# Pool-engine ordering around the gather and scatter-add of the expert loop

A Trainium2 kernel in raw Bass, reviewed for correctness before it was run.

## The reference

~~~python
import math
import jax
import jax.numpy as jnp
from jax import lax
import numpy as np
D_MODEL = 1024
BATCH = 1
SEQ = 1024
DEPTH = 1
GRID_W = 64
CTX_LEN = 256
HY_WIDTH = 512
HY_ORDER = 2
HY_COLS = (HY_ORDER + 1) * HY_WIDTH
S5_WIDTH = 512
S5_GROUP = 16
S5_GROUPS = S5_WIDTH // S5_GROUP
S5_STATE = 64
MIX_WIDTH = HY_WIDTH + S5_WIDTH
IN_COLS = HY_COLS + S5_WIDTH
SHORT_CONV = 3
POS_EMB_DIM = 33
FILTER_WIDTH = 64
FILTER_OUT = HY_ORDER * 2 * HY_WIDTH
DECAY_FAST = 0.3
DECAY_SLOW = 1.5
DECAY_TARGET = 1e-2
N_EXPERTS = 16
EXPERT_FF = 2816
CAPACITY_FACTOR = 2
N_MOD = 6
NORM_EPS = 1e-6
kernel_name = "hybrid_hyena_s5_ec_dit_block"
def rmsnorm(x, g):
    xf = x.astype(jnp.float32)
    y = xf * lax.rsqrt(jnp.mean(xf * xf, axis=-1, keepdims=True) + NORM_EPS)
    return (y * g.astype(jnp.float32)).astype(x.dtype)
def adaln(cond, w, b):
    return jnp.split(jax.nn.silu(cond) @ w + b, N_MOD, axis=-1)
def modulate(h, shift, scale):
    return h * (1.0 + scale[:, None]) + shift[:, None]
def short_conv_rows(z, rows, w, b):
    bsz, length, ch = z.shape
    zr = z.reshape(bsz, rows, length // rows, ch)
    p = jnp.pad(zr, ((0, 0), (0, 0), (1, 1), (0, 0)))
    y = p[:, :, :-2] * w[0] + p[:, :, 1:-1] * w[1] + p[:, :, 2:] * w[2] + b
    return y.reshape(bsz, length, ch)
def hyena_filter_spectra(length, w1, b1, freq, w2, b2, w3, b3):
    f32 = jnp.float32
    w1, b1, freq, w2, b2, w3, b3 = [a.astype(f32) for a in (w1, b1, freq, w2, b2, w3, b3)]
    t = jnp.linspace(0.0, 1.0, length, dtype=f32)[:, None]
    bands = (POS_EMB_DIM - 1) // 2
    omega = 2.0 * math.pi * jnp.arange(length, dtype=f32)[:, None] / length
    f = jnp.linspace(1e-4, bands - 1, bands, dtype=f32)[None, :]
    feats = jnp.concatenate([t, jnp.cos(f * omega), -jnp.sin(f * omega)], axis=-1)
    h = jnp.sin(freq[0] * (feats @ w1 + b1))
    h = jnp.sin(freq[1] * (h @ w2 + b2))
    h = (h @ w3 + b3).reshape(length, HY_ORDER, 2, HY_WIDTH)
    deltas = jnp.abs(jnp.linspace(math.log(DECAY_TARGET) / DECAY_FAST,
                                  math.log(DECAY_TARGET) / DECAY_SLOW, HY_WIDTH, dtype=f32))
    h = h * jnp.exp(-t * deltas)[:, None, None, :]
    fwd, bwd = h[:, :, 0], h[:, :, 1]
    k = jnp.concatenate([fwd, jnp.zeros((1,) + fwd.shape[1:], f32), bwd[:0:-1]], axis=0)
    k = k / jnp.sum(jnp.abs(k), axis=0, keepdims=True)
    return jnp.fft.rfft(k, axis=0)
def long_conv(u, kf, bias):
    length = u.shape[1]
    uf = jnp.fft.rfft(u, n=2 * length, axis=1)
    y = jnp.fft.irfft(uf * kf[None], n=2 * length, axis=1)[:, :length]
    return y + u * bias.astype(jnp.float32)
def hyena_branch(z, rows, conv_w, conv_b, filt, hy_bias):
    length = z.shape[1]
    z = short_conv_rows(z, rows, conv_w, conv_b).astype(jnp.float32)
    v, x1, x2 = jnp.split(z, 3, axis=-1)
    kf = hyena_filter_spectra(length, *filt)
    y = x1 * long_conv(v, kf[:, 0], hy_bias[0])
    return x2 * long_conv(y, kf[:, 1], hy_bias[1])
def _diag_binop(e1, e2):
    a1, b1 = e1
    a2, b2 = e2
    return a1 * a2, a2 * b1 + b2
def s5_discretize(lam_re, lam_im, log_step, b_re, b_im):
    f32 = jnp.float32
    lam = lax.complex(lam_re.astype(f32), lam_im.astype(f32))
    lam_bar = jnp.exp(lam * jnp.exp(log_step.astype(f32))[:, None])
    b_bar = ((lam_bar - 1.0) / lam)[..., None] * lax.complex(b_re.astype(f32), b_im.astype(f32))
    return lam_bar, b_bar
def s5_scan(u_tm, lam_bar, b_bar, init, reverse):
    bu = jnp.einsum('lbgh,gph->lbgp', u_tm.astype(jnp.complex64), b_bar)
    edge = bu.shape[0] - 1 if reverse else 0
    bu = bu.at[edge].add(lam_bar * init)
    a = jnp.broadcast_to(lam_bar[None, None], (bu.shape[0], 1) + lam_bar.shape)
    _, states = lax.associative_scan(_diag_binop, (a, bu), reverse=reverse, axis=0)
    return states
def s5_states(u, lam_re, lam_im, log_step, b_re, b_im, init_f, init_b):
    bsz, length, _ = u.shape
    u_tm = jnp.transpose(u.reshape(bsz, length, S5_GROUPS, S5_GROUP), (1, 0, 2, 3))
    lam_f, bb_f = s5_discretize(lam_re[0], lam_im[0], log_step[0], b_re[0], b_im[0])
    lam_b, bb_b = s5_discretize(lam_re[1], lam_im[1], log_step[1], b_re[1], b_im[1])
    st_f = s5_scan(u_tm, lam_f, bb_f, init_f, False)
    st_b = s5_scan(u_tm, lam_b, bb_b, init_b, True)
    return st_f, st_b
def s5_readout(u, st_f, st_b, c_re, c_im, d, glu_w, glu_b):
    f32 = jnp.float32
    bsz, length, _ = u.shape
    c_f = lax.complex(c_re[0].astype(f32), c_im[0].astype(f32))
    c_b = lax.complex(c_re[1].astype(f32), c_im[1].astype(f32))
    y = jnp.real(jnp.einsum('lbgp,ghp->blgh', st_f, c_f) + jnp.einsum('lbgp,ghp->blgh', st_b, c_b))
    y = y.reshape(bsz, length, S5_WIDTH) + d.astype(f32) * u
    y = jax.nn.gelu(y)
    return y * jax.nn.sigmoid(y @ glu_w.astype(f32) + glu_b.astype(f32))
def expert_choice_ffn(h, router_w, w_gate, w_up, w_down):
    n, dm = h.shape[1], h.shape[2]
    cap = CAPACITY_FACTOR * n // N_EXPERTS
    aff = jax.nn.softmax(jnp.einsum('bnd,de->bne', h, router_w).astype(jnp.float32), axis=-1)
    gates, idx = lax.top_k(jnp.swapaxes(aff, 1, 2), cap)
    xg = jax.vmap(lambda hb, ib: hb[ib])(h, idx)
    def expert(args):
        xe, wg, wu, wd = args
        return (jax.nn.silu(xe @ wg) * (xe @ wu)) @ wd
    ye = lax.map(expert, (jnp.swapaxes(xg, 0, 1), w_gate, w_up, w_down))
    ye = jnp.swapaxes(ye, 0, 1) * gates[..., None].astype(h.dtype)
    return jax.vmap(lambda ib, yb: jnp.zeros((n, dm), yb.dtype).at[ib.reshape(-1)].add(yb.reshape(-1, dm)))(idx, ye)
def setup_inputs(seed: int = 0) -> dict:
    key = jax.random.key(seed)
    ks = iter(jax.random.split(key, 40))
    f32 = jnp.float32
    def nrm(shape, scale):
        return scale * jax.random.normal(next(ks), shape, f32)
    D, L = D_MODEL, DEPTH
    G, P, H = S5_GROUPS, S5_STATE, S5_GROUP
    return {
        "x": nrm((BATCH, SEQ, D), 1.0),
        "c": nrm((BATCH, D), 1.0),
        "ctx": nrm((BATCH, CTX_LEN, D), 1.0),
        "c_ctx": nrm((D,), 1.0),
        "mod_w": nrm((L, D, N_MOD * D), D ** -0.5),
        "mod_b": nrm((L, N_MOD * D), 0.01),
        "norm1_g": 1.0 + nrm((L, D), 0.02),
        "norm2_g": 1.0 + nrm((L, D), 0.02),
        "w_in": nrm((L, D, IN_COLS), D ** -0.5),
        "w_out": nrm((L, MIX_WIDTH, D), MIX_WIDTH ** -0.5),
        "conv_w": nrm((L, SHORT_CONV, HY_COLS), SHORT_CONV ** -0.5),
        "conv_b": nrm((L, HY_COLS), 0.01),
        "hy_w1": nrm((L, POS_EMB_DIM, FILTER_WIDTH), POS_EMB_DIM ** -0.5),
        "hy_b1": nrm((L, FILTER_WIDTH), 0.1),
        "hy_freq": 1.0 + nrm((L, 2, FILTER_WIDTH), 0.02),
        "hy_w2": nrm((L, FILTER_WIDTH, FILTER_WIDTH), FILTER_WIDTH ** -0.5),
        "hy_b2": nrm((L, FILTER_WIDTH), 0.1),
        "hy_w3": nrm((L, FILTER_WIDTH, FILTER_OUT), FILTER_WIDTH ** -0.5),
        "hy_b3": nrm((L, FILTER_OUT), 0.01),
        "hy_bias": nrm((L, HY_ORDER, HY_WIDTH), 1.0),
        "s5_lam_re": -0.5 + nrm((L, 2, G, P), 0.01),
        "s5_lam_im": math.pi * jnp.arange(P, dtype=f32) + nrm((L, 2, G, P), 0.01),
        "s5_log_step": jax.random.uniform(next(ks), (L, 2, G), f32, math.log(1e-3), math.log(1e-1)),
        "s5_b_re": nrm((L, 2, G, P, H), (2.0 * H) ** -0.5),
        "s5_b_im": nrm((L, 2, G, P, H), (2.0 * H) ** -0.5),
        "s5_c_re": nrm((L, 2, G, H, P), (2.0 * P) ** -0.5),
        "s5_c_im": nrm((L, 2, G, H, P), (2.0 * P) ** -0.5),
        "s5_d": nrm((L, S5_WIDTH), 1.0),
        "s5_glu_w": nrm((L, S5_WIDTH, S5_WIDTH), S5_WIDTH ** -0.5),
        "s5_glu_b": nrm((L, S5_WIDTH), 0.01),
        "router_w": nrm((L, D, N_EXPERTS), D ** -0.5),
        "ex_w_gate": nrm((L, N_EXPERTS, D, EXPERT_FF), D ** -0.5),
        "ex_w_up": nrm((L, N_EXPERTS, D, EXPERT_FF), D ** -0.5),
        "ex_w_down": nrm((L, N_EXPERTS, EXPERT_FF, D), EXPERT_FF ** -0.5),
        "final_g": 1.0 + nrm((D,), 0.02),
    }
def reference(x, c, ctx, c_ctx, mod_w, mod_b, norm1_g, norm2_g, w_in, w_out, conv_w, conv_b,
              hy_w1, hy_b1, hy_freq, hy_w2, hy_b2, hy_w3, hy_b3, hy_bias,
              s5_lam_re, s5_lam_im, s5_log_step, s5_b_re, s5_b_im, s5_c_re, s5_c_im, s5_d,
              s5_glu_w, s5_glu_b, router_w, ex_w_gate, ex_w_up, ex_w_down, final_g):
    rows = x.shape[1] // GRID_W
    bsz = x.shape[0]
    for l in range(DEPTH):
        last = l == DEPTH - 1
        sh1, sc1, g1, sh2, sc2, g2 = adaln(c, mod_w[l], mod_b[l])
        csh1, csc1, cg1, csh2, csc2, cg2 = adaln(c_ctx[None], mod_w[l], mod_b[l])
        filt = (hy_w1[l], hy_b1[l], hy_freq[l], hy_w2[l], hy_b2[l], hy_w3[l], hy_b3[l])
        s5_par = (s5_lam_re[l], s5_lam_im[l], s5_log_step[l], s5_b_re[l], s5_b_im[l])
        s5_out = (s5_c_re[l], s5_c_im[l], s5_d[l], s5_glu_w[l], s5_glu_b[l])
        hc = modulate(rmsnorm(ctx, norm1_g[l]), csh1, csc1)
        u_c = (hc @ w_in[l][:, HY_COLS:]).astype(jnp.float32)
        zero = jnp.zeros((bsz, S5_GROUPS, S5_STATE), jnp.complex64)
        stc_f, stc_b = s5_states(u_c, *s5_par, zero, zero)
        init_f, init_b = stc_f[-1], stc_b[0]
        if not last:
            yc = jnp.concatenate([hyena_branch(hc @ w_in[l][:, :HY_COLS], 1, conv_w[l], conv_b[l], filt, hy_bias[l]),
                                  s5_readout(u_c, stc_f, stc_b, *s5_out)], axis=-1)
            ctx = ctx + cg1[:, None] * (yc.astype(ctx.dtype) @ w_out[l])
            hc2 = modulate(rmsnorm(ctx, norm2_g[l]), csh2, csc2)
            ctx = ctx + cg2[:, None] * expert_choice_ffn(hc2, router_w[l], ex_w_gate[l], ex_w_up[l], ex_w_down[l])
        h = modulate(rmsnorm(x, norm1_g[l]), sh1, sc1)
        z = h @ w_in[l]
        u = z[..., HY_COLS:].astype(jnp.float32)
        st_f, st_b = s5_states(u, *s5_par, init_f, init_b)
        y = jnp.concatenate([hyena_branch(z[..., :HY_COLS], rows, conv_w[l], conv_b[l], filt, hy_bias[l]),
                             s5_readout(u, st_f, st_b, *s5_out)], axis=-1)
        x = x + g1[:, None] * (y.astype(x.dtype) @ w_out[l])
        h2 = modulate(rmsnorm(x, norm2_g[l]), sh2, sc2)
        x = x + g2[:, None] * expert_choice_ffn(h2, router_w[l], ex_w_gate[l], ex_w_up[l], ex_w_down[l])
    return rmsnorm(x, final_g)
_drawn_inputs = setup_inputs
def setup_inputs(seed=0):
    import zlib
    import numpy as np
    out = dict(_drawn_inputs(seed))
    spreads = {}
    factors = {'ctx': 7.234,
     'c_ctx': 5.882,
     'norm2_g': 2.953,
     'conv_b': 3.532,
     'hy_freq': 7.3,
     'hy_b3': 4.465,
     's5_lam_re': 8.0,
     's5_log_step': 2.907,
     's5_b_re': 2.98,
     's5_b_im': 2.987,
     's5_c_re': 2.834,
     's5_glu_b': 8.0,
     'final_g': 2.841}
    for name, (base, spread) in spreads.items():
        noise = np.random.default_rng([zlib.crc32(name.encode()), seed]).standard_normal(out[name].shape)
        drawn = base * np.exp(spread * noise) if base else spread * noise
        out[name] = jnp.asarray(drawn.astype(out[name].dtype))
    for name, factor in factors.items():
        out[name] = (out[name] * factor).astype(out[name].dtype)
    return out
~~~

## The kernel before

This version passed the check below.

Parts that the change does not touch are left out, as marked.

~~~python
import math
from contextlib import ExitStack
import concourse.bass as bass
import numpy as np
from concourse import mybir
F32 = mybir.dt.float32
I32 = mybir.dt.int32
U32 = mybir.dt.uint32
ALU = mybir.AluOpType
ACT = mybir.ActivationFunctionType
AX = mybir.AxisListType
P = 128
D = 1024
SEQ = 1024
CTX = 256
TOK = CTX + SEQ
KD = D // P
GRID = 64
HY = 512
HQ = HY // P
S5W = 512
NG, NP, NH = 32, 64, 16
PAIRS = NG // 2
T = 8
CH = TOK // T
CCH = CTX // T
XCH = SEQ // T
EPS = 1e-6
NE, FF, CAP = 16, 2816, 128
HALF = SEQ // 2
FEATS, FW = 33, 64
ROUND = 12582912.0
TURN = 6.2831845
INV_TURN = 1.0 / (2.0 * math.pi)
NEXP = 2 * (T + 1)
ROWS = {"c": (0, 8), "c_ctx": (8, 8), "norm1": (16, 8), "conv": (24, 36), "conv_b": (60, 12),
        "d": (72, 4), "glu_b": (76, 4)}
NROWS = 80
def shape_constants():
# ... lines 40 to 64 left out
    out["steps"] = np.tile(steps.astype(np.float32), (P, 1))
    out["identity"] = np.eye(P, dtype=np.float32)
    return out
class Links:
    def __init__(self, eng, sem):
        self.eng, self.sem, self.n = eng, sem, 0
    def __call__(self, ins):
        self.n += 1
        ins.then_inc(self.sem, 1)
        self.eng.wait_ge(self.sem, self.n)
def bcast(ap, shape):
    return ap.unsqueeze(len(shape) - 1).to_broadcast(shape)
class Core:
    def __init__(self, nc, ctx, ins, consts, out):
        self.nc, self.ctx, self.i, self.c, self.out = nc, ctx, ins, consts, out
        self.arena = ctx.enter_context(nc.sbuf_tensor("arena", [P, 52224], F32))
        self.ps = ctx.enter_context(nc.psum_tensor("psum", [P, 8, 512], F32))
# ... lines 82 to 94 left out
        self.bc = at(176, 20).rearrange("p (b n) -> p b n", b=5)
        small = at(196, 8)
        self.cols = small[:, 0:NROWS]
        self.mod_cols = small[:, 80:112].rearrange("p (j w) -> p j w", w=2)
        self.ident = small[:, 128:256]
        self.ones = small[:, 256:384]
        self.rstd = small[:, 384:400]
        self.inv_col = small[:, 400:404]
        self.scale1 = small[:, 404:420].rearrange("p (w k) -> p w k", w=2)
        self.gate_t = small[:, 420:436]
        self.idx_t = small[:, 436:452].bitcast(I32)
        self.idx_now = small[:, 452:453].bitcast(U32)
        self.silu_c = small[:, 460:476]
        self.inv_row = small[:, 512:1024]
        self.small = small
        self.extra = small[:, 1024:2048]
        self.G1, self.A2, self.SH2, self.G2, self.FG = range(5)
        self.z_u = nc.dram_tensor("scratch_u", (S5W, T, CH), F32).ap()
        self.z_y = nc.dram_tensor("scratch_y", (S5W, T, XCH), F32).ap()
        self.h2 = nc.dram_tensor("scratch_h2", (SEQ, D), F32).ap()
        self.moe = nc.dram_tensor("scratch_moe", (SEQ, D), F32).ap()
        self.stage_sems = []
    def sem(self, name):
        self.stage_sems.append(self.nc.alloc_semaphore(name=name))
# ... lines 119 to 124 left out
def modulation(k):
# ... lines 126 to 131 left out
    norm2 = k.tmp[:, 3400:3400 + D]
    loaded, ready, turned, silu, wgot = k.sem("m_rows"), k.sem("m_const"), k.sem("m_turned"), k.sem("m_silu"), [k.sem(f"m_w{s}") for s in range(2)]
    bgot = [k.sem(f"m_b{s}") for s in range(2)]
    mm, ev, tr, rows_in, own, zeroed = k.sem("m_mm"), k.sem("m_ev"), k.sem("m_tr"), k.sem("m_bc"), k.sem("m_own"), k.sem("m_zero")
    NCH = 6 * D // 512
    with nc.Block() as block:
        @block.sync
        def _(sp):
# ... lines 140 to 150 left out
            for n in range(NCH):
# ... lines 152 to 155 left out
                sp.dma_start(bias[:, n % 2, :], k.i["mod_b"][0:1, n * 512:(n + 1) * 512].to_broadcast([P, 512])).then_inc(bgot[n % 2], 16)
        @block.gpsimd
        def _(pool):
            nc.gpsimd.memset(k.ones, 1.0).then_inc(ready, 1)
            nc.gpsimd.memset(k.spec, 0.0).then_inc(ready, 1)
            pool.dma_start(norm2, k.i["norm2_g"].to_broadcast([P, D])).then_inc(rows_in, 16)
            pool.dma_start(k.bc[:, k.FG, :], k.i["final_g"].rearrange("(a n) -> a n", a=1).to_broadcast([P, D])).then_inc(rows_in, 16)
            pool.wait_ge(ready, 2)
            pool.dma_start(k.moe.rearrange("(p r) n -> p (r n)", p=P), k.spec.rearrange("p a f c -> p (a f c)")).then_inc(zeroed, 16)
            pool.wait_ge(zeroed, 16)
        @block.tensor
        def _(pe):
            pe.wait_ge(loaded, 128)
            nc.tensor.transpose(ps[:, 7, 0:NROWS], rows, k.ident[0:NROWS, 0:NROWS]).then_inc(turned, 1)
            pe.wait_ge(silu, 1)
            for n in range(NCH):
                pe.wait_ge(wgot[n % 2], 16 * (n // 2 + 1))
# ... lines 173 to 187 left out
        def _(act):
            act.wait_ge(turned, 1)
            nc.scalar.activation(k.silu_c, ps[:, 7, 0:16], ACT.Silu).then_inc(silu, 1)
        @block.vector
        def _(dve):
            link = Links(dve, own)
            dve.wait_ge(turned, 1)
            dve.wait_ge(silu, 1)
            link(nc.vector.tensor_copy(k.cols, ps[:, 7, 0:NROWS]))
            for n in range(NCH):
# ... lines 198 to 214 left out
def projection(k):
    nc, ps = k.nc, k.ps
    NT = TOK // P
    xin = k.at(120, 12).rearrange("p (s n) -> p s n", s=3)
    xn = k.at(132, 8).rearrange("p (s n) -> p s n", s=2)
    sq = k.at(140, 4)
    got, ss, own_v, own_s, norm, tr, ev, tdone = k.sem("p_x"), k.sem("p_ss"), k.sem("p_dve"), k.sem("p_act"), k.sem("p_norm"), k.sem("p_tr"), k.sem("p_ev"), k.sem("p_sqrt")
    got3 = [k.sem(f"p_x{s}") for s in range(3)]
    with nc.Block() as block:
        @block.sync
# ... lines 225 to 273 left out
    ubuf = k.tmp[:, 0:2 * TOK].rearrange("p (s n) -> p s n", s=2)
    wgot = [k.sem(f"p_w{s}") for s in range(4)]
    mm, mid, conv, uout, own2 = k.sem("p_mm"), k.sem("p_mid"), k.sem("p_conv"), [k.sem(f"p_uout{s}") for s in range(2)], k.sem("p_own2")
    NCT = 16
    with nc.Block() as block:
# ... lines 279 to 315 left out
        def _(dve):
# ... lines 317 to 324 left out
            for q in range(HQ):
# ... lines 326 to 333 left out
                nc.vector.tensor_copy(o[:, :, CCH:CH], z).then_inc(conv, 1)
    tr, ev = k.sem("v_tr"), k.sem("v_ev")
    with nc.Block() as block:
        @block.tensor
# ... lines 338 to 355 left out
def filters(k, order):
# ... lines 357 to 373 left out
    ab = k.at(64, 8).rearrange("p (b w c) -> p b w c", b=2, w=2)
    absd = k.sem(tag + "abs")
    acc = k.extra[:, HY:2 * HY]
    loaded, mm, sv, own, kf, pss, sine = k.sem(tag + "load"), k.sem(tag + "mm"), k.sem(tag + "scale"), k.sem(tag + "own"), k.sem(tag + "k"), k.sem(tag + "norm"), k.sem(tag + "sine")
    hready = k.sem(tag + "h")
    wts = {"hy_w1": w1, "hy_w2": w2}
    with nc.Block() as block:
# ... lines 381 to 391 left out
        def _(pe):
# ... lines 393 to 413 left out
            last.then_inc(mm, 1)
        @block.gpsimd
        def _(pool):
            for j in range(8):
                pool.wait_ge(absd, j + 1)
                if j == 0:
                    nc.gpsimd.tensor_tensor(acc, ab[:, 0, 0, :], ab[:, 0, 1, :], ALU.add).then_inc(pss, 1)
                    pool.wait_ge(pss, 1)
                else:
                    for w in range(2):
                        nc.gpsimd.tensor_tensor(acc, acc, ab[:, j % 2, w, :], ALU.add).then_inc(pss, 1)
                        pool.wait_ge(pss, 2 * j + w)
        @block.scalar
        def _(act):
# ... lines 428 to 436 left out
        def _(dve):
# ... lines 438 to 465 left out
            nc.vector.reciprocal(k.inv_col, ps[:, 1, 0:HQ])
    ring = [k.sem(tag + f"ring{s}") for s in range(4)]
    mm2, cp, own2, done = k.sem(tag + "mm2"), k.sem(tag + "cp"), k.sem(tag + "own2"), k.sem(tag + "done")
    half = k.tmp[:, 0:4 * HY].rearrange("p (b w c) -> p b w c", b=2, w=2)
    with nc.Block() as block:
# ... lines 471 to 503 left out
def long_conv(k, order):
    nc, ps = k.nc, k.ps
    tag = f"l{order}_"
    g = k.greg.rearrange("p (a f c) -> p a f c", a=4, f=4)
    ring = [k.sem(tag + f"ring{s}") for s in range(4)]
    half = k.at(152, 8).rearrange("p (b w c) -> p b w c", b=2, w=2)
    u = k.at(160, 16).rearrange("p (w c) -> p w c", w=8)
    mm, cp, own, done, inv, fin = k.sem(tag + "mm"), k.sem(tag + "cp"), k.sem(tag + "own"), k.sem(tag + "done"), k.sem(tag + "inv"), k.sem(tag + "fin")
    with nc.Block() as block:
        @block.sync
# ... lines 514 to 589 left out
def s5(k):
    nc, ps = k.nc, k.ps
    NC = 2 * PAIRS
# ... lines 593 to 637 left out
    sb = [k.at(70 + 2 * i, 2).rearrange("p (c h) -> p c h", c=NC) for i in range(2)]
    loaded, turned, own, aready, adone, pz, spread, bdz = (k.sem("s_" + n) for n in ("load", "turned", "own", "aready", "adone", "pz", "spread", "bdz"))
    with nc.Block() as block:
        @block.sync
# ... lines 642 to 655 left out
        NL = (4 + 4 + 64) * 16
        @block.gpsimd
        def _(pool):
            nc.gpsimd.memset(bd, 0.0).then_inc(bdz, 1)
        @block.tensor
        def _(pe):
# ... lines 662 to 736 left out
def s5_half(k, hh, b):
# ... lines 738 to 741 left out
    S = lambda n: k.sem(tag + n)
# ... lines 743 to 746 left out
    def table(tt, link, out, cre, cim, first, sign, s0, s1):
        for d in range(2):
# ... lines 749 to 761 left out
            if sign < 0:
                link((nc.gpsimd if tt == nc.gpsimd.tensor_tensor else nc.vector).tensor_scalar(out[:, 1, d], out[:, 1, d], -1.0, None, ALU.mult))
    with nc.Block() as block:
        @block.sync
# ... lines 766 to 776 left out
        def _(dve):
            link = Links(dve, own)
            table(nc.vector.tensor_tensor, link, ep, bbar[:, 0], bbar[:, 1], (T + 2, 0), 1, t3, t4)
            nc.vector.tensor_copy(k.small[:, 476:477], k.small[:, 480:481]) if False else None
            n = link.n
            nc.vector.tensor_copy(t3[:, 0:1], t4[:, 0:1]).then_inc(epd, 1)
# ... lines 783 to 786 left out
            for a in range(8):
                dve.wait_ge(lmm, a + 1)
                nc.vector.tensor_copy(lw[:, a, :], ps[0:32, 4 + a % 2, 0:240]).then_inc(lev, 1)
        @block.gpsimd
        def _(pool):
            link = Links(pool, pown)
            table(nc.gpsimd.tensor_tensor, link, ot, ct[:, 0], ct[:, 1], (1, T + 1), -1, pt[:, 0:1024], pt[:, 1024:2048])
            nc.gpsimd.memset(pt[:, 0:1], 0.0).then_inc(osem, 1)
        @block.tensor
        def _(pe):
# ... lines 797 to 896 left out
        def _(sp):
            sp.wait_ge(oev, 4)
            dst = k.z_y.rearrange("(g h) t j -> t h g j", h=NH)
            for t in range(T):
                sp.dma_start(dst[t, :, 16 * hh:16 * hh + 16, :], ys[NH * t:NH * t + NH, :, :]).then_inc(yput, 16)
            sp.wait_ge(yput, 128)
def glu_and_out(k):
    nc, ps = k.nc, k.ps
    yl = k.at(0, 16).rearrange("p (q n) -> p q n", q=4)
    ul = k.at(16, 16).rearrange("p (q n) -> p q n", q=4)
    gw = k.at(48, 8).rearrange("p (q n) -> p q n", q=4)
    y5 = k.at(56, 16).rearrange("p (q n) -> p q n", q=4)
    sg = k.at(72, 8).rearrange("p (s n) -> p s n", s=4)
    wo = k.at(80, 32).rearrange("p (k n) -> p k n", k=KD)
    x2 = k.x2v
    loaded, pre, gel, mm, sig, fin, got, omm, own, xg, wgot = (k.sem("g_" + n) for n in ("load", "pre", "gelu", "mm", "sig", "fin", "got", "omm", "own", "x", "w"))
    with nc.Block() as block:
        @block.sync
        def _(sp):
            sp.dma_start(yl, k.z_y.rearrange("(q p) t j -> p q (t j)", p=P)).then_inc(loaded, 16)
            for q in range(4):
                sp.dma_start(ul[:, q, :].rearrange("p (t j) -> p t j", t=T), k.z_u[q * P:(q + 1) * P, :, CCH:CH]).then_inc(loaded, 16)
            sp.dma_start(gw, k.i["s5_glu_w"].rearrange("l (q p) n -> p (l q) n", p=P)).then_inc(wgot, 16)
            sp.dma_start(wo, k.i["w_out"].rearrange("l (q p) n -> p (l q) n", p=P)).then_inc(wgot, 16)
            sp.dma_start(x2, k.i["x"].rearrange("b (m p) n -> p (b m) n", p=P)).then_inc(xg, 16)
        @block.vector
        def _(dve):
            link = Links(dve, own)
            dve.wait_ge(loaded, 80)
            r = ROWS["d"][0]
            for q in range(4):
                nc.vector.scalar_tensor_tensor(yl[:, q, :], ul[:, q, :], k.cols[:, r + q:r + q + 1], yl[:, q, :], ALU.mult, ALU.add).then_inc(pre, 1)
            for n in range(8):
                q, h = divmod(n, 2)
                dve.wait_ge(sig, n + 1)
                o = y5[:, q, :].rearrange("p (j t) -> p t j", t=T)[:, 4 * h:4 * h + 4, :]
                a = yl[:, q, 512 * h:512 * h + 512].rearrange("p (t j) -> p t j", t=4)
                nc.vector.tensor_tensor(o, sg[:, n % 4, :].rearrange("p (t j) -> p t j", t=4), a, ALU.mult).then_inc(fin, 1)
            dve.wait_ge(xg, 16)
            for n in range(16):
                m, h = divmod(n, 2)
                dve.wait_ge(omm, n + 1)
                t = sg[:, n % 4, :]
                if n >= 4:
                    dve.wait_ge(got, n - 3)
                else:
                    dve.wait_ge(fin, 8)
                link(nc.vector.tensor_tensor(t, ps[:, 4 + n % 4, :], k.bc[:, k.G1, h * 512:(h + 1) * 512], ALU.mult))
                nc.vector.tensor_tensor(x2[:, m, h * 512:(h + 1) * 512], x2[:, m, h * 512:(h + 1) * 512], t, ALU.add).then_inc(got, 1)
                dve.wait_ge(got, n + 1)
        @block.scalar
        def _(act):
            for q in range(4):
                act.wait_ge(pre, q + 1)
                nc.scalar.activation(yl[:, q, :], yl[:, q, :], ACT.Gelu_apprx_tanh).then_inc(gel, 1)
            r = ROWS["glu_b"][0]
            for n in range(8):
                q, h = divmod(n, 2)
                act.wait_ge(mm, n + 1)
                if n >= 4:
                    act.wait_ge(fin, n - 3)
                nc.scalar.activation(sg[:, n % 4, :], ps[:, n % 4, :], ACT.Sigmoid, bias=k.cols[:, r + q:r + q + 1]).then_inc(sig, 1)
        @block.tensor
        def _(pe):
            pe.wait_ge(gel, 4)
            pe.wait_ge(wgot, 32)
            for n in range(8):
                q, h = divmod(n, 2)
                if n >= 4:
                    pe.wait_ge(sig, n - 3)
                for kk in range(4):
                    last = nc.tensor.matmul(ps[:, n % 4, :], gw[:, kk, q * P:(q + 1) * P], yl[:, kk, 512 * h:512 * h + 512], start=kk == 0, stop=kk == 3)
                last.then_inc(mm, 1)
            pe.wait_ge(fin, 8)
            for n in range(16):
                m, h = divmod(n, 2)
                if n >= 4:
                    pe.wait_ge(got, n - 3)
                for kk in range(8):
                    src = (k.x2t if kk < 4 else y5)[:, kk % 4, m * P:(m + 1) * P]
                    last = nc.tensor.matmul(ps[:, 4 + n % 4, :], src, wo[:, kk, h * 512:(h + 1) * 512], start=kk == 0, stop=kk == 7)
                last.then_inc(omm, 1)
def route(k):
    nc, ps = k.nc, k.ps
    x2 = k.x2v
    h2 = k.at(0, 12).rearrange("p (s n) -> p s n", s=3)
    h2t = k.at(12, 8).rearrange("p (s n) -> p s n", s=2)
    sq = k.at(20, 4)
    rw = k.at(24, 1)[:, 0:128].rearrange("p (k e) -> p k e", k=KD)
    lg = k.at(25, 1)[:, 0:128].rearrange("p (m e) -> p m e", m=8)
    red = k.at(26, 1)[:, 0:32]
    aff = k.at(48, 4)[0:NE, :]
    vals = k.at(52, 1)[0:NE, 0:CAP]
    idx = k.at(53, 1)[0:NE, 0:CAP].bitcast(U32)
    idf = k.at(54, 1)[0:NE, 0:CAP]
    loaded, ss, mean, rt, hh, own, tr, tev, lmm, ex, atr, own3, ftr, exd = (k.sem("r_" + n) for n in ("load", "ss", "mean", "sqrt", "h2", "own", "tr", "tev", "lmm", "exp", "atr", "own3", "ftr", "exd"))
    put = [k.sem(f"r_put{s}") for s in range(3)]
    with nc.Block() as block:
        @block.sync
        def _(sp):
            sp.dma_start(rw, k.i["router_w"].rearrange("l (k p) e -> p (l k) e", p=P)).then_inc(loaded, 16)
            for m in range(8):
                sp.wait_ge(hh, m + 1)
                sp.dma_start(k.h2[m * P:(m + 1) * P, :], h2[:, m % 3, :]).then_inc(put[m % 3], 16)
            for s in range(3):
                sp.wait_ge(put[s], 16 * len(range(s, 8, 3)))
        @block.scalar
        def _(act):
            for m in range(8):
                if m:
                    act.wait_ge(ss, m)
                nc.scalar.activation(sq, x2[:, m, :], ACT.Square, accum_out=k.rstd[:, m:m + 1]).then_inc(ss, 1)
            act.wait_ge(mean, 1)
            nc.scalar.activation(k.rstd[:, 0:8], k.rstd[:, 0:8], ACT.Sqrt).then_inc(rt, 1)
            for m in range(8):
                act.wait_ge(tr, m + 1)
                if m >= 2:
                    act.wait_ge(lmm, m - 1)
                nc.scalar.activation(h2t[:, m % 2, :], ps[:, 2 * (m % 2):2 * (m % 2) + 2, :].rearrange("p b n -> p (b n)"), ACT.Copy).then_inc(tev, 1)
            act.wait_ge(ex, 1)
            nc.scalar.activation(lg, lg, ACT.Exp).then_inc(exd, 1)
        def logits(pe, m):
            pe.wait_ge(tev, m + 1)
            for kk in range(KD):
                last = nc.tensor.matmul(ps[:, 4, m * NE:(m + 1) * NE], h2t[:, m % 2, kk * P:(kk + 1) * P], rw[:, kk, :], start=kk == 0, stop=kk == KD - 1)
            last.then_inc(lmm, 1)
        @block.tensor
        def _(pe):
            pe.wait_ge(loaded, 16)
            for m in range(8):
                pe.wait_ge(hh, m + 1)
                if m >= 2:
                    pe.wait_ge(tev, m - 1)
                for kk in range(KD):
                    last = nc.tensor.transpose(ps[:, 2 * (m % 2) + kk // 4, (kk % 4) * P:(kk % 4 + 1) * P], h2[:, m % 3, kk * P:(kk + 1) * P], k.ident)
                last.then_inc(tr, 1)
                if m:
                    logits(pe, m - 1)
            logits(pe, 7)
            pe.wait_ge(ex, 2)
            for m in range(8):
                last = nc.tensor.transpose(ps[0:NE, 5 + m // 4, (m % 4) * P:(m % 4 + 1) * P], lg[:, m, :], k.ident)
            last.then_inc(atr, 1)
            pe.wait_ge(ex, 3)
            nc.tensor.transpose(ps[:, 4, 0:NE], vals, k.ident[0:NE, 0:NE])
            nc.tensor.transpose(ps[:, 4, NE:2 * NE], idf, k.ident[0:NE, 0:NE]).then_inc(ftr, 1)
        @block.vector
        def _(dve):
            link = Links(dve, own)
            dve.wait_ge(ss, 8)
            r = k.rstd[:, 0:8]
            nc.vector.tensor_scalar(r, r, 1.0 / D, EPS, ALU.mult, ALU.add).then_inc(mean, 1)
            dve.wait_ge(rt, 1)
            link(nc.vector.reciprocal(r, r))
            for m in range(8):
                if m >= 3:
                    dve.wait_ge(put[m % 3], 16 * (m // 3))
                    dve.wait_ge(tr, m - 2)
                o = h2[:, m % 3, :]
                link(nc.vector.scalar_tensor_tensor(o, x2[:, m, :], k.rstd[:, m:m + 1], k.bc[:, k.A2, :], ALU.mult, ALU.mult))
                nc.vector.tensor_tensor(o, o, k.bc[:, k.SH2, :], ALU.add).then_inc(hh, 1)
            dve.wait_ge(lmm, 8)
            z = ps[:, 4, 0:128].rearrange("p (m e) -> p m e", m=8)
            mx, sm = red[:, 0:8], red[:, 8:16]
            link(nc.vector.tensor_reduce(mx, z, AX.X, ALU.max))
            nc.vector.tensor_tensor(lg, z, bcast(mx, [P, 8, NE]), ALU.subtract).then_inc(ex, 1)
            dve.wait_ge(exd, 1)
            link(nc.vector.tensor_reduce(sm, lg, AX.X, ALU.add))
            link(nc.vector.reciprocal(sm, sm))
            nc.vector.tensor_tensor(lg, lg, bcast(sm, [P, 8, NE]), ALU.mult).then_inc(ex, 1)
            dve.wait_ge(atr, 1)
            link(nc.vector.tensor_copy(aff, ps[0:NE, 5:7, :].rearrange("p b n -> p (b n)")))
            for i in range(CAP // 8):
                s = slice(8 * i, 8 * i + 8)
                link(nc.vector.max(vals[:, s], aff))
                nc.vector.max_index(idx[:, s], vals[:, s], aff)
                link(nc.vector.match_replace(aff, vals[:, s], aff, -1.0))
            nc.vector.tensor_copy(idf, idx).then_inc(ex, 1)
            dve.wait_ge(ftr, 1)
            nc.vector.tensor_copy(k.gate_t, ps[:, 4, 0:NE])
            link(nc.vector.tensor_copy(k.idx_t, ps[:, 4, NE:2 * NE]))
def experts(k):
    nc, ps = k.nc, k.ps
    W = 512
    widths = [(f, min(W, FF - f)) for f in range(0, FF, W)]
    NCW = len(widths)
    FT = FF // P
    NS = 6
    LOADS = 3 * NCW
    assert LOADS % NS == 0
    ring = k.at(0, 16 * NS).rearrange("p (s n) -> p s n", s=NS)
    pos = 16 * NS
    xe = k.at(pos, 4)
    xt = k.at(pos + 4, 4).rearrange("p (k t) -> p k t", k=KD)
    act_ = k.at(pos + 8, 11)
    actt = k.at(pos + 19, 11).rearrange("p (f t) -> p f t", t=P)
    ye = k.at(pos + 30, 4)
    sg = k.at(pos + 34, 4).rearrange("p (s n) -> p s n", s=2)
    got = [k.sem(f"e_ring{s}") for s in range(NS)]
    free = [k.sem(f"e_free{s}") for s in range(NS)]
    idxr, gat, xtr, xev, silu, amul, atr, aev, yev, put = (k.sem("e_" + n) for n in ("idx", "gather", "xtr", "xev", "silu", "amul", "atr", "aev", "yev", "put"))
    USES = LOADS // NS
    def used(e, n):
        return e * USES + n // NS + 2
    NTR = -(-FT // 4)
    wg = k.i["ex_w_gate"].rearrange("l e (k p) f -> l e p k f", p=P)
    wu = k.i["ex_w_up"].rearrange("l e (k p) f -> l e p k f", p=P)
    wd = k.i["ex_w_down"].rearrange("l e (f p) n -> l e p f n", p=P)
    with nc.Block() as block:
        @block.sync
        def _(sp):
            with sp.Fori(0, NE) as e:
                for n in range(LOADS):
                    s = n % NS
                    sp.wait_ge(free[s], e * USES + n // NS + 1)
                    if n < 2 * NCW:
                        f0, w = widths[n // 2]
                        src = (wg, wu)[n % 2][0, bass.ds(e, 1), :, :, f0:f0 + w].rearrange("e p k f -> p (e k) f")
                        dst = ring[:, s, 0:KD * w].rearrange("p (k f) -> p k f", k=KD)
                    else:
                        c = n - 2 * NCW
                        t = min(4, FT - 4 * c)
                        src = wd[0, bass.ds(e, 1), :, 4 * c:4 * c + t, :].rearrange("e p f n -> p (e f) n")
                        dst = ring[:, s, 0:t * D].rearrange("p (f n) -> p f n", f=t)
                    sp.dma_start(dst, src).then_inc(got[s], 16)
        @block.gpsimd
        def _(pool):
            with pool.Fori(0, NE) as e:
                nc.gpsimd.tensor_copy(k.idx_now, k.idx_t[:, bass.ds(e, 1)].bitcast(U32)).then_inc(idxr, 1)
                pool.wait_ge(idxr, e + 1)
                pool.wait_ge(idxr, 1)
                pool.indirect_dma_start(xe, None, k.h2, bass.IndirectOffsetOnAxis(ap=k.idx_now, axis=0)).then_inc(gat, 16)
                pool.wait_ge(gat, e * 16 + 16)
                pool.wait_ge(yev, e + 1)
                pool.wait_ge(idxr, 1)
                pool.indirect_dma_start(k.moe, bass.IndirectOffsetOnAxis(ap=k.idx_now, axis=0), ye, None, compute_op=ALU.add).then_inc(put, 16)
                pool.wait_ge(put, e * 16 + 16)
        @block.tensor
        def _(pe):
            for s in range(NS):
                pe.sem_inc(free[s], 1)
            with pe.Fori(0, NE) as e:
                pe.wait_ge(gat, e * 16 + 16)
                for kk in range(KD):
                    last = nc.tensor.transpose(ps[:, 4 + kk // 4, (kk % 4) * P:(kk % 4 + 1) * P], xe[:, kk * P:(kk + 1) * P], k.ident)
                last.then_inc(xtr, 1)
                pe.wait_ge(xev, e + 1)
                for c, (f0, w) in enumerate(widths):
                    if c >= 2:
                        pe.wait_ge(amul, e * NCW + c - 1)
                    for g in range(2):
                        n = 2 * c + g
                        s = n % NS
                        pe.wait_ge(got[s], e * (16 * USES) + 16 * (n // NS + 1))
                        m = ring[:, s, 0:KD * w].rearrange("p (k f) -> p k f", k=KD)
                        for kk in range(KD):
                            last = nc.tensor.matmul(ps[:, 2 * (c % 2) + g, 0:w], xt[:, kk, :], m[:, kk, :], start=kk == 0, stop=kk == KD - 1)
                        last.then_inc(free[s], 1)
                for b in range(NTR):
                    t = min(4, FT - 4 * b)
                    pe.wait_ge(amul, e * NCW + min(b + 1, NCW))
                    if b >= 2:
                        pe.wait_ge(aev, e * NTR + b - 1)
                    for i in range(t):
                        f = 4 * b + i
                        last = nc.tensor.transpose(ps[:, 4 + b % 2, i * P:(i + 1) * P], act_[:, f * P:(f + 1) * P], k.ident)
                    last.then_inc(atr, 1)
                pe.wait_ge(yev, e)
                for c in range(NCW):
                    t = min(4, FT - 4 * c)
                    n = 2 * NCW + c
                    s = n % NS
                    pe.wait_ge(got[s], e * (16 * USES) + 16 * (n // NS + 1))
                    pe.wait_ge(aev, e * NTR + c + 1)
                    for h in range(2):
                        for i in range(t):
                            f = 4 * c + i
                            last = nc.tensor.matmul(ps[:, 6 + h, :], actt[:, f, :], ring[:, s, i * D + h * 512:i * D + (h + 1) * 512], start=f == 0, stop=f == FT - 1)
                    last.then_inc(free[s], 1)
        @block.scalar
        def _(act):
            with act.Fori(0, NE) as e:
                act.wait_ge(xtr, e + 1)
                nc.scalar.activation(xt.rearrange("p k t -> p (k t)"), ps[:, 4:6, :].rearrange("p b n -> p (b n)"), ACT.Copy).then_inc(xev, 1)
                for c, (f0, w) in enumerate(widths):
                    act.wait_ge(free[2 * c % NS], used(e, 2 * c))
                    nc.scalar.activation(sg[:, c % 2, 0:w], ps[:, 2 * (c % 2), 0:w], ACT.Silu).then_inc(silu, 1)
                for b in range(NTR):
                    t = min(4, FT - 4 * b)
                    act.wait_ge(atr, e * NTR + b + 1)
                    nc.scalar.activation(actt[:, 4 * b:4 * b + t, :].rearrange("p f t -> p (f t)"), ps[:, 4 + b % 2, 0:t * P], ACT.Copy).then_inc(aev, 1)
        @block.vector
        def _(dve):
            with dve.Fori(0, NE) as e:
                for c, (f0, w) in enumerate(widths):
                    dve.wait_ge(silu, e * NCW + c + 1)
                    dve.wait_ge(free[(2 * c + 1) % NS], used(e, 2 * c + 1))
                    nc.vector.tensor_tensor(act_[:, f0:f0 + w], sg[:, c % 2, 0:w], ps[:, 2 * (c % 2) + 1, 0:w], ALU.mult).then_inc(amul, 1)
                dve.wait_ge(free[(LOADS - 1) % NS], used(e, LOADS - 1))
                dve.wait_ge(put, e * 16)
                nc.vector.tensor_scalar(ye, ps[:, 6:8, :].rearrange("p b n -> p (b n)"), k.gate_t[:, bass.ds(e, 1)], None, ALU.mult).then_inc(yev, 1)
def finish(k):
    nc = k.nc
    x2 = k.x2v
    m_ = k.at(0, 32).rearrange("p (m n) -> p m n", m=8)
    sq = k.at(32, 4)
    loaded, add, ss, mean, rt, put, own = (k.sem("z_" + n) for n in ("load", "add", "ss", "mean", "sqrt", "put", "own"))
    outd = k.sem("z_out")
    with nc.Block() as block:
        @block.sync
        def _(sp):
            sp.dma_start(m_, k.moe.rearrange("(m p) n -> p m n", p=P)).then_inc(loaded, 16)
            for m in range(8):
                sp.wait_ge(put, m + 1)
                sp.dma_start(k.out[0, m * P:(m + 1) * P, :], m_[:, m, :]).then_inc(outd, 16)
            sp.wait_ge(outd, 128)
        @block.scalar
        def _(act):
            for m in range(8):
                act.wait_ge(add, m + 1)
                if m:
                    act.wait_ge(ss, m)
                nc.scalar.activation(sq, x2[:, m, :], ACT.Square, accum_out=k.rstd[:, m:m + 1]).then_inc(ss, 1)
            act.wait_ge(mean, 1)
            nc.scalar.activation(k.rstd[:, 0:8], k.rstd[:, 0:8], ACT.Sqrt).then_inc(rt, 1)
        @block.vector
        def _(dve):
            link = Links(dve, own)
            dve.wait_ge(loaded, 16)
            for m in range(8):
                link(nc.vector.tensor_tensor(m_[:, m, :], m_[:, m, :], k.bc[:, k.G2, :], ALU.mult))
                nc.vector.tensor_tensor(x2[:, m, :], x2[:, m, :], m_[:, m, :], ALU.add).then_inc(add, 1)
            dve.wait_ge(ss, 8)
            dve.wait_ge(add, 8)
            r = k.rstd[:, 0:8]
            nc.vector.tensor_scalar(r, r, 1.0 / D, EPS, ALU.mult, ALU.add).then_inc(mean, 1)
            dve.wait_ge(rt, 1)
            link(nc.vector.reciprocal(r, r))
            for m in range(8):
                nc.vector.scalar_tensor_tensor(m_[:, m, :], x2[:, m, :], k.rstd[:, m:m + 1], k.bc[:, k.FG, :], ALU.mult, ALU.mult).then_inc(put, 1)
def build(nc, ins, consts, out, until=99):
    with ExitStack() as ctx:
        k = Core(nc, ctx, ins, consts, out)
        k.x2v = k.at(140, 32).rearrange("p (m n) -> p m n", m=8)
        stages = [lambda: modulation(k), lambda: filters(k, 0), lambda: projection(k), lambda: long_conv(k, 0), lambda: filters(k, 1),
                  lambda: long_conv(k, 1), lambda: s5(k), lambda: glu_and_out(k), lambda: route(k), lambda: experts(k), lambda: finish(k)]
        for s in stages[:until]:
            s()
            k.end_stage()
_INS = ["x", "c", "ctx", "c_ctx", "mod_w", "mod_b", "norm1_g", "norm2_g", "w_in", "w_out", "conv_w", "conv_b",
        "hy_w1", "hy_b1", "hy_freq", "hy_w2", "hy_b2", "hy_w3", "hy_b3", "hy_bias",
        "s5_lam_re", "s5_lam_im", "s5_log_step", "s5_b_re", "s5_b_im", "s5_c_re", "s5_c_im", "s5_d",
        "s5_glu_w", "s5_glu_b", "router_w", "ex_w_gate", "ex_w_up", "ex_w_down", "final_g"]
def kernel(**inputs):
    import numpy as _np
    import concourse.bacc as _bacc
    from concourse import mybir as _mybir
    from concourse.bass_utils import run_bass_kernel_spmd as _run
    nc = _bacc.Bacc("TRN2", target_bir_lowering=False, num_devices=1)
    arrays, ins, consts = {}, {}, {}
    for name in _INS:
        a = _np.ascontiguousarray(inputs[name])
        arrays[f"in_{name}"] = a
        ins[name] = nc.dram_tensor(f"in_{name}", a.shape, _mybir.dt.from_np(a.dtype), kind="ExternalInput").ap()
    for name, a in shape_constants().items():
        arrays[f"const_{name}"] = a
        consts[name] = nc.dram_tensor(f"const_{name}", a.shape, _mybir.dt.from_np(a.dtype), kind="ExternalInput").ap()
    out = nc.dram_tensor("out", (1, SEQ, D), _mybir.dt.float32, kind="ExternalOutput").ap()
    build(nc, ins, consts, out)
    r = _run(nc, [arrays], core_ids=[0])
    return r.results[0]["out"]
~~~

## The change

In the expert stage, each Pool trip copies one expert's token indices, gathers those rows and later scatter-adds the weighted result into the accumulator. The change puts a small Pool engine instruction between each trip-dependent semaphore wait and the indirect DMA that follows it, in place of a second wait on a constant. A one-element scratch cell is zeroed once before the loop and then added to itself, so the inserted instruction has a harmless result. Data flow and the other engines are unchanged.

~~~diff
--- before.py
+++ after.py
@@ -1093,9 +1093,9 @@
     ye = k.at(pos + 30, 4)
     sg = k.at(pos + 34, 4).rearrange("p (s n) -> p s n", s=2)
     got = [k.sem(f"e_ring{s}") for s in range(NS)]
     free = [k.sem(f"e_free{s}") for s in range(NS)]
-    idxr, gat, xtr, xev, silu, amul, atr, aev, yev, put = (k.sem("e_" + n) for n in ("idx", "gather", "xtr", "xev", "silu", "amul", "atr", "aev", "yev", "put"))
+    spared, idxr, gat, xtr, xev, silu, amul, atr, aev, yev, put = (k.sem("e_" + n) for n in ("spared", "idx", "gather", "xtr", "xev", "silu", "amul", "atr", "aev", "yev", "put"))
     USES = LOADS // NS
     def used(e, n):
         return e * USES + n // NS + 2
     NTR = -(-FT // 4)
@@ -1120,16 +1120,19 @@
                         dst = ring[:, s, 0:t * D].rearrange("p (f n) -> p f n", f=t)
                     sp.dma_start(dst, src).then_inc(got[s], 16)
         @block.gpsimd
         def _(pool):
+            spare = k.small[0:1, 480:481]
+            nc.gpsimd.memset(spare, 0.0).then_inc(spared, 1)
+            pool.wait_ge(spared, 1)
             with pool.Fori(0, NE) as e:
                 nc.gpsimd.tensor_copy(k.idx_now, k.idx_t[:, bass.ds(e, 1)].bitcast(U32)).then_inc(idxr, 1)
                 pool.wait_ge(idxr, e + 1)
-                pool.wait_ge(idxr, 1)
+                nc.gpsimd.tensor_tensor(spare, spare, spare, ALU.add)
                 pool.indirect_dma_start(xe, None, k.h2, bass.IndirectOffsetOnAxis(ap=k.idx_now, axis=0)).then_inc(gat, 16)
                 pool.wait_ge(gat, e * 16 + 16)
                 pool.wait_ge(yev, e + 1)
-                pool.wait_ge(idxr, 1)
+                nc.gpsimd.tensor_tensor(spare, spare, spare, ALU.add)
                 pool.indirect_dma_start(k.moe, bass.IndirectOffsetOnAxis(ap=k.idx_now, axis=0), ye, None, compute_op=ALU.add).then_inc(put, 16)
                 pool.wait_ge(put, e * 16 + 16)
         @block.tensor
         def _(pe):
~~~

## The check

The check is the build for the chip, then a run in the instruction-level simulator with its race detector on. The run must end, and the outputs must be finite and agree with the reference within bounds. The ways it can end:

A. it passes
B. a data race: two accesses to the same memory (SBUF, PSUM or DRAM) that nothing orders, a PSUM bank conflict among them
C. a semaphore race: a wait that different increments can meet, or an increment or clear that is not ordered with a wait and can change what the wait sees
D. deadlock or hang: instructions wait on each other for ever, whether the build finds the cycle, the simulator stops, or the run times out
E. NaN or inf turns up in an output or on the way
F. wrong values: finite, but they differ from the reference by more than the check allows
G. a read of memory that was never written or still holds another tile's data, or an access out of bounds
H. the build refuses the kernel: no space, an operand or instruction that the hardware rules do not allow, or a check of the builder such as low-precision accumulation
I. the chip stops the program with an error

## The review, before the run

**Scratch cell `spare` (least trusted).** The cell is `k.small[0:1, 480:481]`, and only Pool touches it.
- The memset is signalled and waited for: `nc.gpsimd.memset(spare, 0.0).then_inc(spared, 1)`, then `pool.wait_ge(spared, 1)`. The first add of trip 0 is therefore ordered and reads written bytes.
- Each trip then runs `nc.gpsimd.tensor_tensor(spare, spare, spare, ALU.add)` twice. Neither add carries a `then_inc`, so over 16 trips there are 32 read-modify-writes of one cell with no completion signal of their own.

Second add of trip e to first add of trip e+1: the `tensor_copy` into `idx_now` lies between them. It increments `idxr`, and `pool.wait_ge(idxr, e + 1)` precedes the add. A later compute instruction of the same engine completing covers the earlier compute instruction. `route` relies on that rule when `max_index` goes unsignalled and the linked `match_replace` follows it. This pair is closed.

First add to second add of the same trip: between them stand the gather, `pool.wait_ge(gat, e * 16 + 16)` and `pool.wait_ge(yev, e + 1)`.
- `gat` is incremented by the DMA, which does not touch `spare`. DMA completion reports that the DMA's data landed, not that an earlier Pool compute instruction wrote its result.
- `yev` comes from DVE, whose chain goes back through PE and ACT to `gat`. No Pool compute completion is in it.
- The second add therefore reads and overwrites a cell whose previous write nothing has reported finished: read-after-write and write-after-write.

The rest of the kernel treats such pairs as needing a wait. `filters` waits on `pss` after each Pool add into `acc`. `route` and `finish` wait on `ss` before ACT overwrites its dead scratch `sq`. `Links` waits after each DVE step that is passed to it. `modulation` waits on `ready` before a Pool DMA reads what a Pool memset wrote, so a DMA issue is not taken as a fence. The Trainium skill, "GPSIMD Engine Reference", says instruction completion gates only what waits on its semaphore. Its stale-read case is across Q7 cores; this cell is on partition 0, one core, so silicon would probably behave. A happens-before detector could still report the pair in trip 0.

**`idx_now`.** The copy increments `idxr` once per trip, and the wait is for e+1. That wait now precedes the add, and the gather follows in Pool program order. The removed `wait_ge(idxr, 1)` was already implied by the e+1 wait. The index is rewritten only after `pool.wait_ge(put, e * 16 + 16)`. Safe.

**`xe`, `ye`, `k.moe`.** PE waits for `gat`. The next gather follows `yev`, which is downstream of PE's transposes of `xe`. The scatter follows `yev >= e+1`. DVE waits for `put >= e*16` before rewriting `ye`, and scatters are serialised by `put`. Unchanged and safe.

**Semaphore counts.** `spared` reaches 1 and is waited for at 1. `idxr` and `yev` end at 16, `gat` and `put` at 256. No wait lost its increment, so there is no deadlock. The name tuple and the unpacking both grew by one in the same position.

**Memory.** Column 480 lies between `silu_c` (460 to 475) and `inv_row` (from 512), clear of `idx_now` at 452. The only visible mention of 480 is in a `... if False else None` expression that never runs. The experts' buffers end at block 134, well below `small` at 196.

**Shapes and legality.** The operands are [1,1] float32 in SBUF, with both inputs in one quadrant, and Pool float adds are already used elsewhere. No PSUM is touched. A build refusal is unlikely.

**Numerics.** The cell stays 0 + 0 = 0 and feeds nothing.

The doubt that remains is whether the detector counts a Pool-issued DMA, or Pool program order, as ordering the two adds. If it does, the version passes.

A 35%, B 57%, C 2%, D 1%, E 0.5%, F 1%, G 1%, H 2%, I 0.5%.

Forecast: B.

## The result

The version failed with a data race.

~~~text
RaceCondition: Single-core race (core 0)
READ(arena) without proper synchronization with prior op WRITE(arena) which is Pool instruction #75, but this READ is only synchronized with Pool instructions through #74.
Prior Instruction I-4884 :  PL TensorTensor wait:S[e_idx]>=R[Pool_tmp_4881] out=[dt.float32@arena_set+50656:[[52224, 1], [1, 1]]] in=[dt.float32@arena_set+50656:[[52224, 1], [1, 1]], dt.float32@arena_set+50656:[[52224, 1], [1, 1]]] op=AluOpType.add 
Current Instruction I-4894 :  PL TensorTensor wait:S[e_yev]>=R[Pool_tmp_4881] out=[dt.float32@arena_set+50656:[[52224, 1], [1, 1]]] in=[dt.float32@arena_set+50656:[[52224, 1], [1, 1]], dt.float32@arena_set+50656:[[52224, 1], [1, 1]]] op=AluOpType.add 
~~~

## The repair

A later version passed the same check. Against the failing version:

~~~diff
--- before.py
+++ after.py
@@ -1121,23 +1121,25 @@
                     sp.dma_start(dst, src).then_inc(got[s], 16)
         @block.gpsimd
         def _(pool):
             spare = k.small[0:1, 480:481]
             nc.gpsimd.memset(spare, 0.0).then_inc(spared, 1)
             pool.wait_ge(spared, 1)
             with pool.Fori(0, NE) as e:
                 nc.gpsimd.tensor_copy(k.idx_now, k.idx_t[:, bass.ds(e, 1)].bitcast(U32)).then_inc(idxr, 1)
                 pool.wait_ge(idxr, e + 1)
-                nc.gpsimd.tensor_tensor(spare, spare, spare, ALU.add)
+                pool.wait_ge(spared, 2 * e + 1)
+                nc.gpsimd.tensor_tensor(spare, spare, spare, ALU.add).then_inc(spared, 1)
                 pool.indirect_dma_start(xe, None, k.h2, bass.IndirectOffsetOnAxis(ap=k.idx_now, axis=0)).then_inc(gat, 16)
                 pool.wait_ge(gat, e * 16 + 16)
                 pool.wait_ge(yev, e + 1)
-                nc.gpsimd.tensor_tensor(spare, spare, spare, ALU.add)
+                pool.wait_ge(spared, 2 * e + 2)
+                nc.gpsimd.tensor_tensor(spare, spare, spare, ALU.add).then_inc(spared, 1)
                 pool.indirect_dma_start(k.moe, bass.IndirectOffsetOnAxis(ap=k.idx_now, axis=0), ye, None, compute_op=ALU.add).then_inc(put, 16)
                 pool.wait_ge(put, e * 16 + 16)
         @block.tensor
         def _(pe):
             for s in range(NS):
                 pe.sem_inc(free[s], 1)
             with pe.Fori(0, NE) as e:
                 pe.wait_ge(gat, e * 16 + 16)
                 for kk in range(KD):
~~~

## Which parts matter

Each of these was run through the same check:

- only the part of the repair at lines 1130 to 1130 (from `nc.gpsimd.tensor_tensor(spare, spare, spare, ALU.add)`) of the failing version: failed with a data race, as before
- only the part of the repair at lines 1134 to 1134 (from `nc.gpsimd.tensor_tensor(spare, spare, spare, ALU.add)`) of the failing version: deadlocked ("DeadlockException: Deadlock detected! / simulate(): machine quiescent with 23 timeline(s) still parked — deadlock: /   core 0 I-4899: parked on SemWait { wait: SyncWait { sync_type: semaphore, id: 112, ant_name: Some("e_spared"), wait_mode: sem_ge_reg, wait_value: None, wait_reg: Some("Pool_tmp_4896") }, receive_overhead_ns: 35 }")

## Why

**The fault.** Both Pool adds in the loop read and write the same cell, `k.small[0:1, 480:481]`, and neither reports completion. The line `nc.gpsimd.tensor_tensor(spare, spare, spare, ALU.add)` stands twice per trip with no `then_inc`, and no later Pool compute instruction that signals stands between the two, so no wait between them tells that the first add has written before the second reads.

**Order of events in one trip.**
1. The `tensor_copy` into `k.idx_now` increments `idxr`, and Pool waits for it with `pool.wait_ge(idxr, e + 1)`.
2. The first add runs (I-4884, which carries the `e_idx` wait).
3. The gather is issued, then Pool waits on `gat` and on `yev`.
4. The second add runs (I-4894, which carries the `e_yev` wait).

`gat` is incremented by the DMA, and `yev` by DVE at the end of a chain that starts at `gat`. Neither increment is made by the first add or by a later Pool compute instruction. The tool says exactly this: the WRITE is Pool instruction #75, while the READ is synchronised with Pool only through #74. Read against the code, #74 is the `tensor_copy` covered by `idxr`; the tool does not name it. The message also settles that neither Pool program order nor the DMA issued in between counts as ordering for this read. It does not name the trip; the pair exists in every trip.

**The repair.** `spared` is 1 after the memset. In trip e the first add waits for 2e + 1 and raises the count to 2e + 2. The second add waits for 2e + 2 and raises it to 2e + 3, which is 2(e + 1) + 1, the value the next trip waits for. Two things close the reported pair: `.then_inc(spared, 1)` on the first add, and `pool.wait_ge(spared, 2 * e + 2)` before the second. This is real ordering: the second add cannot start before the first has completed.

**What the part runs show.**
- With only the first place changed, the first add signals but the second still does not wait, so the data race remains. Had the run got further, trip 1 would have waited for 3 with the count at 2; that was not reached.
- With only the second place changed, the memset leaves the count at 1 and the first add adds nothing. The wait before the second add in trip 0 needs 2. The next increment is on that add, which stands after the wait in the same queue. Pool parks there on `e_spared`, as the deadlock message shows.

As written, the two places must therefore change together. The memset, its wait, the name tuple and the column chosen have no part in the failure.

**Not settled.** The waits and increments inside each place were not run apart. The wait for 2e + 1 may not be needed, and the increment on the second add may be needed only to keep the counts consistent, because the `tensor_copy` and its `idxr` wait already stand between the second add and the next trip's first. A smaller form would signal only the first add and wait for `e + 2` before the second; not run.

## On a chip

Harm from this race on a chip is unlikely: the cell holds 0.0 from the memset, every add gives 0.0 again and nothing reads it for an output, so even a stale read changes nothing. The cell also lies on partition 0, and the Trainium skill's "GPSIMD Engine Reference" describes stale reads between consecutive Pool instructions only where a different core wrote the partition. This rests on the code and that page; nothing was run on a chip.

## The review in hindsight

The review forecast B and named the pair that the tool reported. The deciding step was to ask, for each wait between the two adds, which instruction makes the increment: "`gat` is incremented by the DMA, which does not touch `spare`", and "No Pool compute completion is in it" for `yev`. The message confirms this with its line between #74 and #75.

It was also right to separate this pair from the one that crosses trips, where the copy and its `idxr` wait intervene. The tool reported the pair within a trip, though a run that stops at its first error does not prove the other pair clean.

Two limits remain. The review called the pair "read-after-write and write-after-write"; the tool named only a READ after a WRITE, so the second half rests on the code, where both adds write the same cell. It also kept 35% on a pass because it could not close whether the detector counts a Pool-issued DMA, or Pool program order, as ordering. Its nearest evidence, the `pss` waits after each add into `acc` in `filters`, shows that the code waits in such cases, not that the check demands it, so some doubt was fair.

## What to carry to other kernels

When an instruction is added only for its place in a queue, check its operands as for any other: a scratch cell that a compute instruction on GpSimd, VectorE or ScalarE writes, and a later one on the same engine reads or writes again, needs, between the two accesses, an explicit drain or a wait on an increment that shows the earlier one has completed. For every wait between two accesses, ask which instruction makes the increment; here a DMA's completion and another engine's signal did not vouch for an earlier compute instruction on the issuing engine. Add the increment and the matching wait together and count them over the trips: here the increment without the wait left the race, and the wait without the earlier increment deadlocked.
